# A change to a kernel

A Trainium2 kernel in raw Bass. Each change is traced through the code before it is run; then its result is given, and at the end why.

## The inputs

From the reference program:

~~~python
D_MODEL = 1024
BATCH = 1
SEQ = 256
DEPTH = 1
CHUNK = 64
Q_BLOCK = 2 * CHUNK
HEAD_DIM = 64
CONV_CH = 256
CONV_W = 3
SB_HEADS = 6
FOX_HEADS = 6
SB_DIM = SB_HEADS * HEAD_DIM
FOX_DIM = FOX_HEADS * HEAD_DIM
D_MIX = CONV_CH + SB_DIM + FOX_DIM
D_IN = 3 * CONV_CH + 3 * SB_DIM + 3 * FOX_DIM + FOX_HEADS
N_MOD = 6
N_EXPERTS = 32
TOP_K = 4
D_EXPERT = D_MODEL
SWIGLU_ALPHA = 1.702
SWIGLU_LIMIT = 7.0
EPS = 1e-6
DEPTH_2 = 2
MIX_WIDTH = D_MODEL
A_HEADS = 4
A_HEAD_DIM = MIX_WIDTH // 2 // A_HEADS
A_WIDTH = A_HEADS * A_HEAD_DIM
B_HEADS = 4
B_HEAD_DIM = MIX_WIDTH // 2 // B_HEADS
B_WIDTH = B_HEADS * B_HEAD_DIM
IN_AB = A_WIDTH + 2 * B_WIDTH
CONV_WIDTH = 31
POOL_WINDOWS = (2, 4, 8, 16)
C_GROUPS = len(POOL_WINDOWS)
C_GROUP_DIM = D_MODEL // C_GROUPS
D_FF = int(math.ceil((8 * D_MODEL / 3) / 256) * 256)
N_EVEN = (DEPTH_2 + 1) // 2
N_ODD = DEPTH_2 // 2
RMS_EPS = 1e-6
LN_EPS = 1e-5
_drawn_inputs = setup_inputs
def setup_inputs(seed=0):
    out = dict(first_inputs(seed))
    for name, value in second_inputs(seed + 1).items():
        if name != "x":
            out[name + "_2"] = value
    return out
def setup_inputs(seed=0):
    import zlib
    import numpy as np
    out = dict(_drawn_inputs(seed))
    spreads = {}
    factors = {'sb_q_g': 5.083,
     'sb_k_g': 5.719,
     'fox_q_g': 5.285,
     'fox_k_g': 4.293,
     'router_b': 2.956,
     'b_mlp1': 23.988,
     'b_mlp2': 30.008,
     'conv_b_2': 4.16,
     'conv_ln_b_2': 7.661}
    for name, (base, spread) in spreads.items():
        noise = np.random.default_rng([zlib.crc32(name.encode()), seed]).standard_normal(out[name].shape)
        drawn = base * np.exp(spread * noise) if base else spread * noise
        out[name] = __import__('jax').numpy.asarray(drawn.astype(out[name].dtype))
    for name, factor in factors.items():
        out[name] = (out[name] * factor).astype(out[name].dtype)
    return out
~~~

## The kernel

This version passes the check below. Parts that the changes do not touch are left out, as marked.

~~~python
from contextlib import ExitStack
import numpy as np
import concourse.bass as bass
from concourse import mybir
F32 = mybir.dt.float32
F32R = mybir.dt.float32r
I32 = mybir.dt.int32
ALU = mybir.AluOpType
ACT = mybir.ActivationFunctionType
AX = mybir.AxisListType.X
NRING = 16
SCRATCH = 4096
UNIT = 2048
NEXP = 32
CAP = 64
MORE = 32
LIMIT = CAP + MORE
NFF = 22
BIG = 1.0e30
C_IE, C_T1, C_T2, C_MS, C_CM, C_ONE, C_IOTA, C_END = 0, 384, 512, 640, 768, 1152, 1280, 1408
ROWS = ["norm1_g", "norm2_g", "out_norm_g", "mix0", "mix1", "ffn0", "ffn1"]
RID = {n: i for i, n in enumerate(ROWS)}
GAIN = {"mix0": "mix0", "ffn0": "ffn0", "ffn1": "ffn1"}
CB, CC, CU, SQ, SK, SV, FQ, FK, FV, FL = 0, 256, 512, 768, 1152, 1536, 1920, 2304, 2688, 3072
IN_COLS = [SQ, SK, FV, FQ, FK, SV]
IN_WIDE = [384, 384, 390, 384, 384, 384, 384, 384]
IN_BANKS = [(0, 1), (4, 5), (2, 6), (0, 1), (2, 0), (1, 2), (0, 1), (2, 0)]
PIECES = [(b, kp) for kps in ((0, 1), (2, 3)) for b in range(3) for kp in kps]
PIECES += [(b, kp) for b in range(3, 8) for kp in range(4)]
AT_PIECE = {bk: n for n, bk in enumerate(PIECES)}
HEADS = [range(4), range(4, 6)]
AB = (0, 2, 1, 3)
NPT = 13
YB = (5, 6, 7, 4)
OUT_K = (2, 3, 4, 5, 0, 1, 6, 7)
OUT_KK = (1, 2, 0, 3)
YL_AT = (0, 6, 2, 5, 1, 3, 4, 7)
Y_PARTS = {"sb": (2, 3), "fox": (4, 5, 6, 7), "conv": (0, 1)}
def constants():
    p = np.arange(128)[:, None]
    c = np.arange(128)[None, :]
    t = np.zeros((128, C_END), np.float32)
    t[:, C_IE:C_IE + 384] = (np.arange(384)[None, :] == p + 128)
    t[:, C_T1:C_T1 + 128] = (p <= c)
    t[:, C_T2:C_T2 + 128] = (p > c)
    t[:, C_MS:C_MS + 128] = (p < c)
    causal = np.where(c <= p, 0.0, -BIG)
    t[:, C_CM:C_CM + 128] = causal
    t[:, C_CM + 256:C_CM + 384] = causal
    t[:, C_ONE:C_ONE + 128] = 1.0
    t[:, C_IOTA:C_IOTA + 128] = c % CAP + 1
    return t
def dft_tables():
    def cs(n, scale):
        k = (np.arange(n)[:, None] * np.arange(n)[None, :]) % n
        a = 2.0 * np.pi * k / n
        return np.cos(a) * scale, np.sin(a) * scale
    c2, s2 = cs(256, 1.0 / 16.0)
    c1, s1 = cs(128, 128.0 ** -0.5)
    out = np.zeros((128, 896), np.float32)
# ... lines 61 to 71 left out
        lo = np.clip(pos - w // 2, 0, 256)
        hi = np.clip(pos - w // 2 + w, 0, 256)
# ... lines 74 to 83 left out
    def tick(self, name=None):
        self.n += 1
        if name is not None:
            self.counts[name] = (self.key, self.n)
        return self.sem, 1
# ... lines 89 to 93 left out
LOADS = ["c", "const", "const2", "cumr", "x", "rows", "ab", "fb", "rb", "cw", "cwr", "vr", "gq", "rw", "ab2", "b1", "b2", "ps", "final", "out", "again", "w1_6", "w1_7"]
# ... lines 95 to 111 left out
def ring_order():
# ... lines 113 to 123 left out
    order += [("abc", c) for c in AB] + [("abr", kk) for kk in range(2)] + [("dft",), ("fm",)]
# ... lines 125 to 130 left out
    units, uses, prior, at = {}, [0] * NRING, [None] * NRING, 0
# ... lines 132 to 143 left out
        before = [prior[s]]
        prior[s] = name
# ... lines 146 to 153 left out
def build(nc, I, out, counts, counting):
    with ExitStack() as ctx:
# ... lines 156 to 159 left out
        ring = ctx.enter_context(nc.sbuf_tensor("ring", [128, NRING * UNIT], F32))
# ... lines 161 to 166 left out
        sig = {f"{e}_{s}": Signal(f"{e}_{s}", sem(f"s_{e}_{s}"), counts)
# ... lines 168 to 173 left out
        def done(name):
            if counting and name not in counts:
                return sig["pe_ada"].sem, 1
            key, n = counts[name]
            return sig[key].sem, n
# ... lines 179 to 182 left out
        def landed(name):
            if name in (("w1", 0, 6), ("w1", 0, 7)):
                return s_load[f"w1_{name[2]}"], 16
            s, n, _ = units[held(name)[0]]
# ... lines 187 to 273 left out
        lf, lg, cum = (sm(12).rearrange("p (t h) -> p t h", t=2) for _ in range(3))
# ... lines 275 to 344 left out
        LIN, GLU, SIG = [v1(o_mr, 512), v1(o_mr + 512, 512)], v1(o_mr + 1024, 512), v1(o_qk + 2048, 512)
# ... lines 346 to 421 left out
        def piece(st, n):
            if st == "in":
                name, bufs = ("in", PIECES[n][0], PIECES[n][1] // 2), in_bufs
            elif st == "out":
                name, bufs = ("out", OUT_K[n] // 2), out_bufs
            elif st == "ab":
                name, bufs = ("abc", AB[n // 2]) if n < 8 else ("abr", n // 2 - 4), ab_bufs
            else:
                l = int(st[-1])
                name = (("gate", "up")[n % 4 // 2], l, n // 4) if n < 2 * NFF else ("down", l, (n - 2 * NFF) // 2)
                bufs = ffn_bufs
            hi, lo = bufs[n % len(bufs)]
            m = OUT_K[n] % 2 if st == "out" else n % 2
            if name[0] == "in":
                c = 2 * IN_WIDE[name[1]]
                src = unit(name)[:, c * m:c * m + c].rearrange("p (k n) -> p k n", k=2)
                hi, lo = (w[:, 0:c].rearrange("p (k n) -> p k n", k=2) for w in (hi, lo))
            elif name[0] in ("abc", "gate", "up"):
                src = rows_of(name, 8)[:, :, m * 128:(m + 1) * 128]
                hi, lo = (w.rearrange("p (k n) -> p k n", k=8) for w in (hi, lo))
            elif name[0] == "abr":
                src = rows_of(name, 4)[:, 2 * m:2 * m + 2, :]
                hi, lo = (w.rearrange("p (k n) -> p k n", k=2) for w in (hi, lo))
            else:
                src = rows_of(name, 2)[:, m, :]
# ... lines 447 to 452 stand in the diff
                    "out": lambda: ("out", 2 * OUT_KK.index(name[1]) + 1),
                    "abc": lambda: ("ab", 2 * AB.index(name[1]) + 1),
                    "abr": lambda: ("ab", 9 + 2 * name[1]),
                    "gate": lambda: (f"ffn{name[1]}", 4 * name[2] + 1),
                    "up": lambda: (f"ffn{name[1]}", 4 * name[2] + 3),
                    "down": lambda: (f"ffn{name[1]}", 2 * NFF + 2 * name[2] + 1),
                }[kind]()
                return [(st, "lo", n)]
            if kind == "w1":
                return [("w1", name[1], name[2] + wide(name)), ("w1b", name[1], (0, 1, 2, 2)[name[2] // 2])]
            if kind == "w2":
                return [("w2", name[1], name[2] + wide(name)), ("w2b", name[1])]
            if kind == "dft":
                return [("width", 3)]
            if kind == "outab" and name[1] == 2:
                return [("outab", 3)]
            return [name]
        def mm3(pe, o, lh, ll, rh, rl, first, last):
            pe.matmul(o, lh, rh, start=first, stop=False)
            pe.matmul(o, lh, rl, start=False, stop=False)
            return pe.matmul(o, ll, rh, start=False, stop=last)
        def skip(e, s, n0):
# ... lines 475 to 479 left out
        def _(pe):
# ... lines 481 to 488 left out
            def turn(src, m, bank, name):
                for k in (2 * m, 2 * m + 1):
                    for i in range(2):
                        o = (k % 2) * 256 + i * 128
                        t = pe.transpose(PS[:, bank, o:o + 128], src(i, k), ident)
# ... lines 494 to 507 left out
            def mod_turned(h):
                b, v = MODS[h]
                o = 3 * h, 16 - 16 * h
                pe.wait_ge(*done(f"mod {'AB'[h]}"))
# ... lines 512 to 514 left out
                t.then_inc(*P.tick(f"mod {'AB'[h]} turned"))
# ... lines 516 to 542 left out
            def project(*pieces):
                for n in pieces:
                    b, kp = PIECES[n]
                    w = IN_WIDE[b]
                    _, hi, lo, _, _ = piece("in", n)
# ... lines 548 to 749 left out
            def out_tile(n, i, ns):
                _, hi, lo, _, _ = piece("out", n)
                k = OUT_K[n]
                c = slice(512 * ns, 512 * ns + 512)
# ... lines 754 to 1046 left out
            def expert(e, here):
# ... lines 1048 to 1050 left out
                for m in range(2, 8):
# ... lines 1052 to 1087 left out
                    if more and m == 5:
# ... lines 1089 to 1095 left out
                        then = pe.value_load(cnt[0:1, e + 1:e + 2], min_val=0, max_val=256)
                    if more and m == 6:
                        if b < 7 and e:
                            pe.wait_ge(*done(("xgt", b + 1, q)))
                        second_gather(e + 1, then > CAP)
# ... lines 1101 to 1107 left out
                if more:
# ... lines 1109 to 1115 left out
                    second_start(e + 1, then > CAP)
# ... lines 1117 to 1149 left out
                return then if more else None
# ... lines 1151 to 1168 left out
            with pe.If(over > LIMIT):
                then = here
                for e in range(NEXP - 6, NEXP):
                    then = expert(e, then)
# ... lines 1173 to 1202 left out
            with pe.Else():
                for Q, n in counted:
                    Q.n = n
                then = here
                for e in range(NEXP - 6, NEXP):
                    then = expert(e, then)
# ... lines 1209 to 1230 left out
            for n in range(8):
                c = 2 * AB[n // 2] + n % 2
                _, hi, lo, _, _ = piece("ab", n)
                pe.wait_ge(*done(("ab", "lo", n)))
# ... lines 1235 to 1239 left out
                t.then_inc(*P.tick(("ab", "used", n)))
                if n == 0:
                    vectors_turned()
            for u in range(4):
                _, hi, lo, _, _ = piece("ab", 8 + u)
                pe.wait_ge(*done(("ab", "lo", 8 + u)))
# ... lines 1246 to 1250 left out
                t.then_inc(*P.tick(("ab", "used", 8 + u)))
# ... lines 1252 to 1293 left out
            def some(gen, n=1):
                for _ in range(n):
# ... lines 1296 to 1329 left out
            part = out_ab(0)
            some(part)
            spread_roots(0)
            some(part, 2)
            part = out_ab(1)
            some(part)
            centre(1)
            for i in range(2):
                for ns in range(2):
                    some_out_ab(i, ns, range(3, 4))
                    if (i, ns) == (0, 1):
                        spread_sums(1)
            pe.wait_ge(*landed(("outab", 2)))
            pe.wait_ge(*done(("yc", 0)))
            some_out_ab(0, 0, range(4, 6))
            spread_roots(1)
            some_out_ab(0, 1, range(4, 6))
            some_out_ab(1, 0, range(4, 6))
            pe.wait_ge(*landed(("outab", 3)))
            pe.wait_ge(*done(("yc", 1)))
            for ns in range(2):
                some_out_ab(0, ns, range(6, 8))
            some_out_ab(1, 0, range(6, 8))
# ... lines 1353 to 1359 stand in the diff
                    bg, bu = [(gu, gu + 1), (gu + 2, gu + 3)][j % 2]
                    for bank in (bg, bu):
                        for m in range(2):
                            n = 4 * j + 2 * (bank == bu) + m
                            _, hi, lo, _, _ = piece(st, n)
                            pe.wait_ge(*done((st, "lo", n)))
                            if bank == bg and m == 0 and j >= 2:
                                pe.wait_ge(*done((st, "gated", j - 2)))
                            for k in range(8):
                                if n == 0 and k % 2 == 0:
                                    turned_ready(st, k)
                                t = mm3(pe, PS[:, bank, m * 256:(m + 1) * 256], hi[:, k, :], lo[:, k, :], HTH[:, k, :],
                                        HTL[:, k, :], k == 0, k == 7)
                            t.then_inc(*P.tick((st, "used", n)))
                def down(k, i, ns):
                    _, hi, lo, _, _ = piece(st, 2 * NFF + k)
                    pe.wait_ge(*done((st, "lo", 2 * NFF + k)))
                    return mm3(pe, PS[:, 4 - gu + 2 * i + ns, :], FTH[:, k, i * 128:(i + 1) * 128],
                               FTL[:, k, i * 128:(i + 1) * 128], hi[:, ns * 512:(ns + 1) * 512],
                               lo[:, ns * 512:(ns + 1) * 512], k == 0, k == NFF - 1)
                for k in range(NFF - 4):
                    if k % 2 == 0:
                        pe.wait_ge(*done((st, "f", k // 2)))
                    for i, ns in LAST:
                        t = down(k, i, ns)
                    t.then_inc(*P.tick((st, "used", 2 * NFF + k)))
                pe.wait_ge(*done((st, "f", NFF // 2 - 1)))
                for ks in ((NFF - 4, NFF - 3), (NFF - 2, NFF - 1)):
                    for ns in range(2):
                        for k in ks:
                            t = down(k, 0, ns)
# ... lines 1391 to 1398 stand in the diff
            pt = unit(("pool",)).rearrange("p (g b n) -> p g b n", g=4, b=2)
            pm = unit(("pmap",)).rearrange("p (g e) -> p g e", g=8)
            def pool_over(i):
                pe.wait_ge(*done(("pool scaled", i)))
                c = slice(0, 256) if i == 0 else slice(120, 256)
                for k in range(8):
                    o = (k % 2) * 256
                    t = pe.matmul(PS[:, 4 + k // 2, o + c.start:o + c.stop], X[:, i, k * 128:(k + 1) * 128],
                                  pt[:, k // 2, i, c], start=i == 0 and k % 2 == 0, stop=i == 1 and k % 2 == 1)
# ... lines 1408 to 1415 stand in the diff
                for g in range(4):
                    b = 2 * i + g // 2
                    pe.wait_ge(*done(("pooled", g)))
                    for c in range(2):
                        t = pe.matmul(PS[:, b, (g % 2) * 256:(g % 2) * 256 + 256],
                                      HT[:, 2 * g + c, i * 128:(i + 1) * 128], pm[:, 2 * g + c, :],
                                      start=c == 0, stop=c == 1)
                    if g % 2:
# ... lines 1424 to 1430 stand in the diff
            def lo(st, n):
                src, h, l, _, _ = piece(st, n)
                dve.wait_ge(*done((st, "hi", n)))
                dve.tensor_tensor(l, src, h.bitcast(F32), ALU.subtract).then_inc(*V.tick((st, "lo", n)))
            def mod_done(b, bank):
                last = {"A": ("modA", 3), "B": ("modB", 3), 1: ("ada", 1, 7), 2: ("scale2", 3), 3: ("gate2", 3)}
                at = {"A": 0, "B": 2, 1: 1, 2: 2, 3: 0}[b]
                dve.wait_ge(*done(last[b]))
                dve.tensor_tensor(modr[:, at, :], PS[:, bank, :], modr[:, at, :], ALU.add).then_inc(*V.tick(f"mod {b}"))
            def a1s1(h):
                v, ks = MODS[h][1], slice(4 * h, 4 * h + 4)
                dve.wait_ge(*done(f"mod {'AB'[h]} turned"))
                dve.scalar_tensor_tensor(out=a1[:, ks], in0=v[:, 1, :], scalar=1.0, in1=gcol[:, ks, RID["norm1_g"]],
                                         op0=ALU.add, op1=ALU.mult).then_inc(*V.tick(f"a1 {'AB'[h]}"))
                dve.tensor_copy(s1[:, ks], v[:, 0, :]).then_inc(*V.tick(f"s1 {'AB'[h]}"))
            def h_part(*ks):
                for k in ks:
                    dve.wait_ge(*done(("xT", k // 2)))
                    dve.wait_ge(*done(f"s1 {'AB'[k // 4]}"))
                    dve.tensor_scalar(hT[:, k, :], xT[:, k, :], a1[:, k:k + 1], s1[:, k:k + 1], ALU.mult,
                                      ALU.add).then_inc(*V.tick(("hT", k)))
            def h_low(*ks):
                for k in ks:
                    dve.wait_ge(*done(("hTH", k)))
                    dve.wait_ge(*done(("hT", k)))
                    dve.tensor_tensor(hTL[:, k, :], hT[:, k, :], hTH[:, k, :].bitcast(F32), ALU.subtract).then_inc(
# ... lines 1457 to 1471 left out
            dve.tensor_tensor(S_, halves[:, :, 0, :], halves[:, :, 1, :], ALU.add).then_inc(*V.tick("S"))
# ... lines 1473 to 1489 left out
            dve.wait_ge(s_load["ab"], 96)
# ... lines 1491 to 1549 left out
            def log_forget():
                dve.wait_ge(*done("lg"))
                dve.scalar_tensor_tensor(out=lf, in0=fl, scalar=0.0, in1=lg, op0=ALU.min, op1=ALU.subtract).then_inc(
# ... lines 1553 to 1561 left out
            def sb_beta(g):
                dve.wait_ge(*done(("sp", g)))
                dve.scalar_tensor_tensor(out=SLB[g], in0=Z[g], scalar=0.0, in1=SL[g], op0=ALU.min,
                                         op1=ALU.subtract).then_inc(*V.tick(("beta", g)))
            def sb_log(g):
                dve.wait_ge(*done(("beta", g)))
                dve.tensor_tensor(SL[g], SLB[g], Z[g], ALU.subtract).then_inc(*V.tick(("sl", g)))
# ... lines 1569 to 1616 left out
            def y_sum(name, src, g0, n):
                dve.wait_ge(*done(("y squares", name)))
                dve.tensor_reduce(gr[:, :, g0:g0 + n], src.rearrange("p t (h d) -> p t h d", d=64), AX, ALU.add).then_inc(
# ... lines 1620 to 1728 left out
            def y_low(*ks):
                for k in ks:
                    o, g = (k % 2) * 256, gk("out_norm_g")(k)
                    dve.wait_ge(*done(("yH", k | 1)))
                    dve.scalar_tensor_tensor(out=yL(k)[:, :], in0=PS[:, YB[k // 2], o:o + 256], scalar=g,
                                             in1=yH[:, k, :].bitcast(F32), op0=ALU.mult, op1=ALU.subtract).then_inc(
# ... lines 1735 to 1784 left out
            def h_rest(i, c0, c1):
                dve.wait_ge(*done(("HH", i)))
                for c in range(2):
                    dve.scalar_tensor_tensor(out=apart(HL[:, i, :], c0, c1)[:, :, c, :], in0=pairs(X[:, i, :], c0, c1)[:, :, c, :],
                                             scalar=rr[i], in1=apart(HH[:, i, :].bitcast(F32), c0, c1)[:, :, c, :],
                                             op0=ALU.mult, op1=ALU.subtract).then_inc(*V.tick(("HL", i)))
# ... lines 1791 to 1824 left out
            def slots(Q, out, src, name):
                dve.tensor_tensor(out, CT(C_IOTA, out.shape[3]).rearrange("p (t q z) -> p t q z", t=1, q=1).to_broadcast(
                    [128, 2, out.shape[2], out.shape[3]]), src.rearrange("p t (q o) -> p t q o", o=1).to_broadcast(
# ... lines 1828 to 1869 left out
            def glu(Q, s, b, nb, gs, after, n_in, n_hid, n_sig, n_out, o=0, turn=0):
                c = slice(o, o + 256 * nb)
                L, G = LIN[s][:, c], GLU[:, c]
                if turn:
                    U = PF[:, 512 * b:512 * (b + nb)].rearrange("p (a q two) -> p q a two", q=turn, two=2)
                    GO, LO = (w.rearrange("p (q a) -> p q a", q=turn) for w in (G, L))
                else:
                    U = PS[:, b:b + nb, :].rearrange("p b (n two) -> p b n two", two=2)
                    GO, LO = (w.rearrange("p (b n) -> p b n", b=nb) for w in (G, L))
# ... lines 1879 to 1882 left out
                dve.scalar_tensor_tensor(out=L, in0=L, scalar=1.0, in1=G, op0=ALU.add, op1=ALU.mult).then_inc(
# ... lines 1884 to 1888 left out
            def ob(tick, s, bank, after, n_f, n_h, n_l):
# ... lines 1890 to 1892 left out
                dve.tensor_tensor(OBL[s], OBF, OBH[s].bitcast(F32), ALU.subtract).then_inc(*tick(n_l))
# ... lines 1894 to 1904 left out
            def xgt2(Q, x, nz, after, name):
                dve.wait_ge(*done(after))
                for n, (m, op) in enumerate(((a2, ALU.mult), (sh2, ALU.add))):
                    src = x if n else PS[:, 2, 0:8 * nz].rearrange("p (k z) -> p k z", k=8)
                    if n:
                        dve.wait_ge(*Q.now())
                    dve.tensor_tensor(x, src, m.rearrange("p (k o) -> p k o", o=1).to_broadcast([128, 8, nz]),
# ... lines 1912 to 1929 left out
            for e in range(NEXP):
# ... lines 1931 to 1952 left out
                if more:
# ... lines 1954 to 1959 left out
                    then = dve.value_load(cnt[0:1, e + 1:e + 2], min_val=0, max_val=256)
                    with dve.If(then > CAP):
# ... lines 1962 to 1991 left out
                here = then
# ... lines 1993 to 2030 left out
            def add(i, ns, src, after, name):
                xs = X[:, i, ns * 512:(ns + 1) * 512]
                dve.wait_ge(*done(after))
                dve.tensor_tensor(xs, xs, src, ALU.add).then_inc(*V.tick((name, i, ns)))
# ... lines 2035 to 2040 left out
                dve.tensor_scalar(rb[i], sqs[i][0], 1.0 / 1024, 1e-6, ALU.mult, ALU.add).then_inc(*V.tick(("rb", l, i)))
            def normed(l, i):
                scale(l, i)
                for n, c in enumerate((slice(0, 256 << (1 - i)), slice(256 << (1 - i), 1024))):
                    dve.tensor_scalar(XN[:, i, c], X[:, i, c], rr[i], None, ALU.mult).then_inc(*V.tick(("normed", l, i, n)))
            def low(l, i, qs):
                for q, b, ks in turns(l, i):
                    if q in qs:
                        dve.wait_ge(*done(("HTH", l, i, q)))
                        for k in ks:
                            c = slice(128 * i, 128 * i + 128)
                            t = dve.scalar_tensor_tensor(out=HTL[:, k, c], in0=turn_at(b, k, l, i),
                                                         scalar=gk(GAIN[l])(k), in1=HTH[:, k, c].bitcast(F32),
                                                         op0=ALU.mult, op1=ALU.subtract)
                        t.then_inc(*V.tick(("HTL", l, i, q)))
            for i in range(2):
                dve.wait_ge(*done(("acc", NEXP - 2, i)))
                dve.wait_ge(*done(("acc2", NEXP - 1)))
                dve.wait_ge(*done(("a acc", NEXP - 1, 2, i)))
                for ns in range(2):
                    add(i, ns, PS[:, 4 * i + ns, :], ("back", NEXP - 1, i), "x2")
                if i == 0:
                    base("mix0", 0)
# ... lines 2064 to 2070 stand in the diff
            low("mix0", 1, [2, 3])
            lo("ab", 1)
            dve.wait_ge(*done("taps turned"))
            dve.tensor_copy(v1(o_cw2, 124), PS[:, 7, 0:124]).then_inc(*V.tick())
            dve.wait_ge(*done("vectors turned"))
            dve.tensor_copy(v1(o_cw2 + 124, 12), PS[:, 6, 0:12]).then_inc(*V.tick("vectors"))
            dve.scalar_tensor_tensor(out=CMX, in0=ones, scalar=-1.0 / 128, in1=ident, op0=ALU.mult, op1=ALU.add).then_inc(
                *V.tick("centring"))
            def u_of(h):
                dve.wait_ge(*done(("g sigmoid", h)))
                dve.wait_ge(*done("u zeroed"))
                dve.tensor_tensor(uT[:, 2 * h:2 * h + 2, 15:271], PS[:, h, :].rearrange("p (c n) -> p c n", c=2),
                                  SGm[:, 2 * h:2 * h + 2, :], ALU.mult).then_inc(*V.tick(("u", h)))
            def taps(h):
                last = [("u", h), ("u", h)]
                for w in range(31 - NPT):
                    for m in range(2):
                        c = 2 * h + m
                        dve.wait_ge(*done(last[m]))
                        last[m] = ("tap", h, w, m)
                        if w == 0:
                            dve.tensor_scalar(cp(c), uT[:, c, 0:256], cw2[:, c, 0:1], cb2[:, c:c + 1], ALU.mult,
                                              ALU.add).then_inc(*V.tick(last[m]))
# ... lines 2094 to 2101 left out
            def some(gen, n):
                for _ in range(n):
# ... lines 2104 to 2121 left out
            for n in range(2, 6):
                lo("ab", n)
            u_of(0)
            t0, t1 = taps(0), taps(1)
            lo("ab", 6)
            some(t0, 1)
            for n in range(7, 10):
                lo("ab", n)
                some(t0, 2)
            u_of(1)
            lo("ab", 10)
            some(t0, 2)
            lo("ab", 11)
# ... lines 2135 to 2157 left out
            low("ffn0", 0, [0])
            add(1, 1, PS[:, 7, :], ("outab", 3), "x3")
            low("ffn0", 0, [1])
            normed("ffn0", 1)
            low("ffn0", 1, range(4))
            def ffn(l, n):
                st, gu = f"ffn{l}", 4 - 4 * l
                for j in range(NFF // 2):
                    while n < 4 * j + 8:
                        lo(st, n)
                        n += 1
                    bg, bu = [(gu, gu + 1), (gu + 2, gu + 3)][j % 2]
                    o = (j % 2) * 512
                    sg, tmp = SGF[:, o:o + 512], TA[:, o:o + 512]
                    h = FTH[:, 2 * j:2 * j + 2, :].rearrange("p c n -> p (c n)")
                    l_ = FTL[:, 2 * j:2 * j + 2, :].rearrange("p c n -> p (c n)")
                    dve.wait_ge(*done((st, "sigmoid", j)))
                    dve.tensor_tensor(sg, sg, PS[:, bg, :], ALU.mult).then_inc(*V.tick())
                    dve.wait_ge(*V.now())
                    dve.tensor_tensor(tmp, sg, PS[:, bu, :], ALU.mult).then_inc(*V.tick((st, "gated", j)))
                    dve.wait_ge(*done((st, "fh", j)))
                    dve.tensor_tensor(l_, tmp, h.bitcast(F32), ALU.subtract).then_inc(*V.tick((st, "f", j)))
                while n < 3 * NFF:
                    lo(st, n)
                    n += 1
            V = sig["dve_ffn0"]
            ffn(0, 2)
            pt = unit(("pool",)).rearrange("p (g b n) -> p g b n", g=4, b=2)
            def pool_scaled(i):
                scale("pool", i)
                if i == 0:
                    dve.wait_ge(*landed(("pool",)))
                w = pt[:, :, i, :] if i == 0 else pt[:, :, i, 120:256]
                dve.tensor_scalar(w, w, rr[i], None, ALU.mult).then_inc(*V.tick(("pool scaled", i)))
            for i in range(2):
                for ns in range(2):
                    add(i, ns, PS[:, 2 * i + ns, :], ("ffn0", "down", i, ns), "x4")
                base("pool", i)
                pool_scaled(i)
            lo("ffn1", 0)
            V = sig["dve_pool"]
            for g in (1, 3):
                dve.wait_ge(*done(("pool",) if g == 3 else ("pool mm", g)))
                dve.tensor_copy(HT[:, 2 * g:2 * g + 2, :].rearrange("p c n -> p (c n)"), PS[:, 4 + g, :]).then_inc(
                    *V.tick(("pooled", g)))
            add(0, 0, PS[:, 0, :], ("mixed1", 0, 0), "x5")
            add(0, 1, PS[:, 1, :], ("mixed1", 0, 1), "x5")
            base("ffn1", 0)
            add(1, 0, PS[:, 2, :], ("mixed1", 1, 0), "x5")
            normed("ffn1", 0)
            add(1, 1, PS[:, 3, :], ("pmap",), "x5")
            base("ffn1", 1)
            normed("ffn1", 1)
            low("ffn1", 0, [0])
            low("ffn1", 1, [0, 1])
            low("ffn1", 0, [1])
            low("ffn1", 1, [2, 3])
            lo("ffn1", 1)
            V = sig["dve_ffn1"]
            ffn(1, 2)
# ... lines 2218 to 2225 left out
            for ns in range(2):
                c = slice(512 * ns, 512 * ns + 512)
# ... lines 2228 to 2235 left out
        def _(act):
            S = sig["act_ada"]
            def hi(st, n):
                src, h, _, name, nb = piece(st, n)
                act.wait_ge(*landed(name))
                if n >= nb:
                    act.wait_ge(*done((st, "used", n - nb)))
                act.activation(h, src, ACT.Copy).then_inc(*S.tick((st, "hi", n)))
# ... lines 2244 to 2259 left out
            def h_high(*ks):
                for k in ks:
                    act.wait_ge(*done(("xT", k // 2)))
                    act.wait_ge(*done(f"s1 {'AB'[k // 4]}"))
# ... lines 2264 to 2335 left out
            def y_square(name, dst, src, *after):
                for a in after:
                    act.wait_ge(*done(a))
                act.activation(dst, src, ACT.Square).then_inc(*S.tick(("y squares", name)))
# ... lines 2340 to 2432 left out
            def square2(i, ns):
                c = slice(512 * ns, 512 * ns + 512)
# ... lines 2435 to 2498 left out
            for e in range(NEXP):
# ... lines 2500 to 2503 left out
                if more:
# ... lines 2505 to 2508 left out
                    then = act.value_load(cnt[0:1, e + 1:e + 2], min_val=0, max_val=256)
# ... lines 2510 to 2513 left out
                else:
                    for h in range(2):
                        c = slice(256 * h, 256 * h + 256)
# ... lines 2517 to 2534 left out
                here = then
# ... lines 2536 to 2556 left out
                    act.wait_ge(*S.now())
                act.activation(rs[:, 4:5], eps, ACT.Sqrt).then_inc(*S.tick())
            def squares(l, name, i):
                for ns in range(2):
                    c = slice(512 * ns, 512 * ns + 512)
                    act.wait_ge(*done((name, i, ns)))
                    act.activation(XS[:, i, c], X[:, i, c], ACT.Square, accum_out=sqs[i][ns]).then_inc(
                        *S.tick(None if ns else ("sq", l, i)))
                    if ns:
                        act.wait_ge(*S.now())
                        act.wait_ge(*done(("rb", l, i)))
                        act.activation(rr[i], sqs[i][1], ACT.Sqrt, scale=1.0 / 1024, bias=rb[i]).then_inc(
                            *S.tick(("sd", l, i)))
                    yield
            def both(l, name, i):
                for _ in squares(l, name, i):
                    pass
            def high(l, i, qs):
                for q, b, ks in turns(l, i):
                    if q in qs:
                        act.wait_ge(*done(("n turned", l, i, q)))
                        for k in ks:
                            t = act.activation(HTH[:, k, 128 * i:128 * i + 128], turn_at(b, k, l, i), ACT.Copy,
# ... lines 2580 to 2588 stand in the diff
            high("mix0", 1, [2, 3])
            hi("ab", 1)
            def sigmoid_table():
                act.wait_ge(*S.now())
                act.activation(rs[:, 4:5], eps, ACT.Sigmoid).then_inc(*S.tick())
            def g_sigmoid(h):
                act.wait_ge(*done(("ab", "used", 4 * h + 3)))
                act.activation(pair(SGm, h), PS[:, 2 + h, :], ACT.Sigmoid).then_inc(*S.tick(("g sigmoid", h)))
            sigmoid_table()
            for n in range(2, 6):
                hi("ab", n)
            g_sigmoid(0)
            def shifted(h):
                act.wait_ge(*done(("u", h)))
                for w in range(NPT):
                    at = 31 - NPT + w
                    q = h * (NPT - 1) + w - 1
                    if w and q >= 8:
                        act.wait_ge(*done(("tapped", (q - 8) // (NPT - 1), (q - 8) % (NPT - 1) + 1)))
                    for m in range(2):
                        c = 2 * h + m
                        o = tap_buf(h, w)[:, 256 * m:256 * m + 256] if w else PC[:, c, :]
                        t = act.activation(o, uT[:, c, at:at + 256], ACT.Copy, scale=cw2[:, c, at:at + 1])
                    t.then_inc(*S.tick(("shifted", h, w)))
                    yield
            def some(gen, n):
                for _ in range(n):
                    next(gen, None)
            part = shifted(0)
            for n in range(6, 10):
                hi("ab", n)
                some(part, 2)
            g_sigmoid(1)
            hi("ab", 10)
            some(part, 1)
            hi("ab", 11)
# ... lines 2625 to 2627 left out
            act.wait_ge(*done(("ab", "used", 11)))
# ... lines 2629 to 2696 left out
            high("ffn0", 0, [0, 1])
            next(part)
            high("ffn0", 1, range(4))
            def ffn(l, n):
                st, gu = f"ffn{l}", 4 - 4 * l
                for j in range(NFF // 2):
                    while n < 4 * j + 8:
                        hi(st, n)
                        n += 1
                    o = (j % 2) * 512
                    sg, tmp = SGF[:, o:o + 512], TA[:, o:o + 512]
                    act.wait_ge(*done((st, "used", 4 * j + 3)))
                    if j >= 2:
                        act.wait_ge(*done((st, "f", j - 2)))
                    act.activation(sg, PS[:, gu + 2 * (j % 2), :], ACT.Sigmoid).then_inc(*S.tick((st, "sigmoid", j)))
                    act.wait_ge(*done((st, "gated", j)))
                    act.activation(FTH[:, 2 * j:2 * j + 2, :].rearrange("p c n -> p (c n)"), tmp, ACT.Copy).then_inc(
                        *S.tick((st, "fh", j)))
                while n < 3 * NFF:
                    hi(st, n)
                    n += 1
            S = sig["act_ffn0"]
            ffn(0, 2)
# ... lines 2720 to 2731 left out
            high("ffn1", 0, [0])
            high("ffn1", 1, [0, 1])
            high("ffn1", 0, [1])
            high("ffn1", 1, [2, 3])
            S = sig["act_ffn1"]
            ffn(1, 2)
# ... lines 2738 to 2745 left out
        def _(pool):
            G = sig["pool_front"]
            def small(n, dst, src):
                pool.dma_start(dst, src).then_inc(s_load[n], 16)
# ... lines 2750 to 2754 left out
            for q in range(2):
                small("ab", modr[64 * q:64 * q + 1, 0:3:2, :],
# ... lines 2757 to 2762 left out
            for q in range(4):
                small("ab", modr[32 * q:32 * q + 1, 1, :], I["b_ada"][:, 2048 + 512 * q:2560 + 512 * q])
# ... lines 2765 to 2769 left out
            pool.memset(v1(o_hT, 1536), 0.0).then_inc(*G.tick("KZ blank"))
            pool.wait_ge(*done("mod A turned"))
            pool.memset(modr[:, 0, :], 0.0).then_inc(*G.tick("mod 0 zeroed"))
            pool.wait_ge(*done("mod B turned"))
            pool.memset(modr[:, 2, :], 0.0).then_inc(*G.tick("mod 2 zeroed"))
# ... lines 2775 to 2779 left out
            pool.wait_ge(*G.now())
            pool.memset(KZ[64:66, 0:6:2, :], 1.0).then_inc(*G.tick())
            pool.memset(KZ[0:2, 1:6:2, :], 1.0).then_inc(*G.tick("KZ zeroed"))
# ... lines 2783 to 2788 left out
            pool.memset(QZ[64:66, 0:6:2, :], 1.0).then_inc(*G.tick())
            pool.memset(QZ[0:2, 1:6:2, :], 1.0).then_inc(*G.tick("QZ ones"))
# ... lines 2791 to 2793 left out
            def strict(g, after, name):
# ... lines 2795 to 2797 left out
                pool.tensor_tensor(d, d, CT(C_MS).rearrange("p (b n) -> p b n", b=1).to_broadcast(
                    [128, 2 * len(HEADS[g]), 128]), ALU.mult).then_inc(*G.tick(name))
            def tapped(g):
# ... lines 2801 to 2803 left out
                for w in range(3):
                    pool.tensor_tensor(vw[g][w], PJ[:, :, CC + 128 * g:CC + 128 * g + 128],
                                       cwb[:, w:w + 1, 128 * g:128 * g + 128].to_broadcast([128, 2, 128]),
                                       ALU.mult).then_inc(*G.tick(("vw", g)))
# ... lines 2808 to 2816 left out
            def y_norm(seg, after, name):
                c0, n, g0 = seg
                pool.wait_ge(*done(("y rec", after)))
                for i in range(2):
                    rb = gr[:, i, g0:g0 + n].rearrange("p (g o) -> p g o", o=1).to_broadcast([128, n, 64])
                    pool.wait_ge(*done(("fo", i)))
                    pool.tensor_tensor(Y[:, i, g0 * 64:(g0 + n) * 64].rearrange("p (g d) -> p g d", d=64),
                                       PJ[:, i, c0:c0 + n * 64].rearrange("p (g d) -> p g d", d=64), rb,
                                       ALU.mult).then_inc(*G.tick(name))
            y_norm(segs[1], "sb", "Y sb")
            y_norm(segs[0], "conv 1", "Y conv")
            pool.wait_ge(*done("Y conv"))
            for j in range(4):
                small("b1", B1raw[32 * j:32 * j + 32, :], I["b_mlp1"][0][:, j // 2 * 1024:j // 2 * 1024 + 1024])
            pool.wait_ge(*done(("out", "used", 5)))
            for g in range(2):
                small("b2", B2[64 * g:64 * g + 32, :], I["b_mlp2"][0][:, 512 * g:512 * g + 512])
            pool.wait_ge(*done("B1H"))
            for g in range(2):
                p0 = 32 + 64 * g
                pool.tensor_tensor(B1S[p0:p0 + 32, :], B1raw[p0:p0 + 32, :], B1S[p0:p0 + 32, :].bitcast(F32),
                                   ALU.subtract).then_inc(*G.tick("B1S"))
            pool.wait_ge(*done(("HH", 1)))
            upper = v1(o_P + 2048, 512)
            pool.wait_ge(*done(("x1", 1, 1)))
            pool.wait_ge(*done(("rec", "n2", 1)))
            pool.wait_ge(*done("B1S"))
            pool.tensor_tensor(upper, X[:, 1, 512:1024], rr[1].to_broadcast([128, 512]), ALU.mult).then_inc(
                *G.tick("upper scaled"))
            pool.wait_ge(*done("upper scaled"))
            pool.wait_ge(*done(("HH", 1)))
            for c in range(2):
# ... lines 2849 to 2854 stand in the diff
                for w in range(1, NPT):
                    pool.wait_ge(*done(("shifted", h, w)))
                    if w == 1:
                        pool.wait_ge(*done(("shifted", h, 0)))
                    else:
                        pool.wait_ge(*done(("tapped", h, w - 1)))
                    pool.tensor_tensor(pair(PC, h), pair(PC, h), tap_buf(h, w), ALU.add).then_inc(*G.tick(("tapped", h, w)))
            pool.wait_ge(*done(("outab", 3)))
            small("ps", PSC, I["pool_scale_2"][0:1, :].to_broadcast([128, 1024]))
            pm = unit(("pmap",)).rearrange("p (g c e) -> p g c e", g=4, c=2)
            pool.wait_ge(s_load["ps"], 16)
            pool.wait_ge(*landed(("pmap",)))
            for g in range(4):
                for c in range(2):
                    pool.tensor_scalar(pm[:, g, c, :], pm[:, g, c, :], gk("mix1")(2 * g + c), None, ALU.mult).then_inc(
                        *G.tick())
            pool.wait_ge(*G.now())
            for g in range(4):
                for c in range(2):
                    pool.tensor_tensor(pm[:, g, c, :], pm[:, g, c, :], PSC[:, 256 * g:256 * g + 256], ALU.mult).then_inc(
                        *G.tick("map scaled"))
            pool.wait_ge(*done(("pmap",)))
            small("final", FG, I["final_g_2"].rearrange("(a n) -> a n", a=1).to_broadcast([128, 1024]))
        @block.sync
        def _(sp):
            def fill(name, view, src):
                s, _, before = units[name]
# ... lines 2882 to 2884 left out
                sp.dma_start(view(ring[:, s * UNIT:(s + 1 + wide(name)) * UNIT]), src).then_inc(s_slot[s], 16)
# ... lines 2886 to 2888 left out
            def small(n, dst, src):
                sp.dma_start(dst, src).then_inc(s_load[n], 16)
# ... lines 2891 to 2902 left out
            def mod_half(part, k):
                for c in range(2):
                    rows = I["w_ada"][0][256 * k + 128 * c:256 * k + 128 * c + 128, 0:2048]
                    fill((part, k), lambda u: u[:, 1024 * c:1024 * c + 1024].rearrange("p (q n) -> p q n", q=2),
                         rows.rearrange("p (q h n) -> p h q n", q=2, h=2)[:, "AB".index(part[-1]), :, :])
# ... lines 2908 to 2965 left out
            for c in AB:
                fill_rows(("abc", c), I["w_in_ab_2"][0], 0, 8, 512 + 256 * c, 256)
# ... lines 2968 to 2986 left out
            for hf in range(2):
                c = slice(512 * hf, 512 * hf + 512)
# ... lines 2989 to 3005 left out
    arrays.update(const=constants(), dft=dft_tables(), pool=pool_tables())
# ... lines 3007 to 3012 left out
~~~

## The check

Each version is built for the chip and then run in the instruction-level simulator with its race detector on. The run must end, and the outputs must be finite and agree with the reference within bounds. A version can fail by a data race, a semaphore race, a deadlock, NaN or inf, wrong values, a read of memory that it has not written, or a refusal by the build. The simulator fills memory that was never written with NaN and refuses most reads of bytes that still belong to an earlier tile.

## Change 1, to the kernel above

~~~diff
--- before.py
+++ after.py
@@ -447,6 +447,8 @@
             return src, hi, lo, name, len(bufs)
         def emptied(name):
             kind = name[0]
+            if name == ("abc", AB[0]):
+                return [("ab", "lo", 0), ("ab", "lo", 1)]
             if kind in ("in", "out", "abc", "abr", "gate", "up", "down"):
                 st, n = {
                     "in": lambda: ("in", AT_PIECE[name[1], 2 * name[2] + 1]),
@@ -1353,7 +1355,7 @@
             some_out_ab(1, 1, range(4, 6))
             turned("ffn0", 0)
             some_out_ab(1, 1, range(6, 8))
-            def ffn(l, then):
+            def ffn(l):
                 st, gu = f"ffn{l}", 4 - 4 * l
                 turned(st, 1)
                 for j in range(NFF // 2):
@@ -1391,8 +1393,6 @@
                         if k == NFF - 1:
                             t.then_inc(*P.tick((st, "down", 0, ns)))
                 for ns in range(2):
-                    if ns:
-                        then()
                     for k in range(NFF - 4, NFF):
                         t = down(k, 1, ns)
                     t.then_inc(*P.tick((st, "down", 1, ns)))
@@ -1408,8 +1408,9 @@
                     if i and k % 2:
                         t.then_inc(*P.tick(("pool",) if k == 7 else ("pool mm", k // 2)))
             P = sig["pe_ffn0"]
-            ffn(0, lambda: pool_over(0))
+            ffn(0)
             P = sig["pe_pool"]
+            pool_over(0)
             pool_over(1)
             pe.wait_ge(*done("map scaled"))
             for i in range(2):
@@ -1424,7 +1425,7 @@
                         t.then_inc(*P.tick(("pmap",) if (i, g) == (1, 3) else ("mixed1", i, g // 2)))
             turned("ffn1", 0)
             P = sig["pe_ffn1"]
-            ffn(1, lambda: None)
+            ffn(1)
         @block.vector
         def _(dve):
             V = sig["dve_ada"]
@@ -2064,7 +2065,6 @@
             base("mix0", 1)
             normed("mix0", 0)
             normed("mix0", 1)
-            lo("ab", 0)
             low("mix0", 0, [0])
             low("mix0", 1, [0, 1])
             low("mix0", 0, [1])
@@ -2580,9 +2580,9 @@
                                                scale=gk(GAIN[l])(k))
                         t.then_inc(*S.tick(("HTH", l, i, q)))
             root_table()
+            hi("ab", 0)
             both("mix0", "x2", 0)
             both("mix0", "x2", 1)
-            hi("ab", 0)
             high("mix0", 0, [0])
             high("mix0", 1, [0, 1])
             high("mix0", 0, [1])
@@ -2849,6 +2849,9 @@
                 pool.tensor_tensor(apart(HL[:, 1, :], 512, 1024)[:, :, c, :], pairs(upper, 0, 512)[:, :, c, :],
                                    apart(HH[:, 1, :].bitcast(F32), 512, 1024)[:, :, c, :], ALU.subtract).then_inc(
                     *G.tick("HL upper"))
+            src, high, low, _, _ = piece("ab", 0)
+            pool.wait_ge(*done(("ab", "hi", 0)))
+            pool.tensor_tensor(low, src, high.bitcast(F32), ALU.subtract).then_inc(*G.tick(("ab", "lo", 0)))
             pool.wait_ge(*done(("HTL", "mix0", 1, 1)))
             pool.memset(v1(o_f + 1024, 4 * UP), 0.0).then_inc(*G.tick("u zeroed"))
             for h in range(2):
~~~

### Trace

1. The diff, hunk by hunk.
 - `emptied`: for `("abc", AB[0])`, that is `("abc", 0)`, it returns `("ab","lo",0)` and `("ab","lo",1)` instead of only the latter.
 - PE `ffn(l, then)` loses its callback, and the call between the two `down 1` halves goes.
 - PE: `pool_over(0)` moves after `ffn(0)` and after `P = sig["pe_pool"]`. It touches PSUM banks 4 to 7.
 - PE: `ffn(1)` loses its empty callback.
 - DVE: `lo("ab", 0)` is removed.
 - ACT: `hi("ab", 0)` moves from after the two `both("mix0", "x2", i)` calls to just after `root_table()`.
 - Pool: after "HL upper", it waits for `("ab","hi",0)`, subtracts into the low buffer and ticks `("ab","lo",0)` on G, which is `pool_front`.

2. Ring release. `AB = (0, 2, 1, 3)`, so pieces 0 and 1 both read the unit `("abc", 0)`. The general entry gives `2 * AB.index(0) + 1 = 1`, so it waits for `lo 1` only. That covered piece 0 while DVE did both in order. Would a refill now overtake Pool's read? The new entry names `lo 0` too, and `lo 0` itself waits on `hi 0`, so ACT's read is covered as well. Returning two names is already done for `w1` and `w2`. The names in the list are both produced: `lo 0` by Pool, `lo 1` by DVE's `lo("ab", 1)`. The fill's loop at lines 2882 to 2884 is left out, but two-entry lists already reach it.

3. Who ticks `("ab","lo",0)`? DVE no longer does; Pool does, once. `tick` stores `(self.key, self.n)` under the name, so `done` gives the `pool_front` semaphore and its count. PE's `pe.wait_ge(*done(("ab", "lo", n)))` at n = 0 therefore waits on Pool. For n = 1, 2 ... 11 DVE still ticks. The later counts of V and G shift by one, and `counts` is filled by the counting build, so no number is written by hand.

4. Semaphore race on `pool_front`? Pool's increments all come from one engine; the two "HL upper" ticks precede the new one and "u zeroed" follows it. The Trainium skill gives GpSimd's queue as strict FIFO per Q7 core and completion as requiring all eight cores, so the count reached includes the subtraction. No other engine is seen to increment G.

5. Operand legality on Pool. For `abc`, `src` is `rows_of(name, 8)[:, :, 0:128]`, with shape [128, 8, 128]; hi and lo are rearranged as `p (k n) -> p k n` with k = 8. All three shapes agree at 1024 elements. The sources are ring and working buffers in SBUF, so the ban on GpSimd in PSUM is not touched. The form `tensor_tensor(x, a, b.bitcast(F32), ALU.subtract)` is used on Pool for `B1S`, whose own `bitcast(F32)` shows an fp32r output. The names `high` and `low` shadow nothing printed in the Pool block.

6. Data dependence of the low half. Pool needs `src` landed and `high` written. `pool.wait_ge(*done(("ab", "hi", 0)))` gives both, because `hi` begins with `act.wait_ge(*landed(name))`. PE's piece 0 reads hi and lo after `lo 0`, hence after `hi 0`.

7. Buffer reuse afterwards. With nb buffer pairs, the second user of pair 0 is piece nb. `hi` waits `("ab","used",nb-nb)` when `n >= nb`, and DVE's `lo` waits that `hi`. PE ticked used 0 only after waiting for Pool's `lo 0`. So DVE's later write into that low buffer is ordered after Pool's write and PE's reads, although the engines now differ.

8. First write of the hi and lo buffers. Formerly ACT wrote `hi 0` after waiting for `("x2", i, ns)`, which DVE ticks after `("back", NEXP - 1, i)`; DVE wrote `lo 0` after its own adds. Both new writes drop those waits. Could buffer pair 0 be bytes that the last expert still uses (LIN, GLU, OBH, OBL), or the `XS` scratch that ACT's squares now write after `hi 0`? The definition of `ab_bufs` and most offsets are in left-out lines. Nothing printed places pair 0 on them. What remains ahead is ACT's own expert work, `landed` for a ring unit whose former tenant was emptied, and on Pool the waits through `("HH", 1)`. This stays an open risk, not a shown fault.

9. Deadlock around the moved hi. ACT at `hi 0` waits for the first `abc` fill. That fill waits for earlier ring tenants to be emptied, which are loads ahead of it in ring order. Does any expert step need ACT's mix0 squares? Those feed `rb`, `sd` and `normed`, all after x2. So ACT's earlier wait holds up nothing that the fill needs. Pool reaches its wait after norm2's work and does nothing for the experts in the printed lines between "HL upper" and "u zeroed". PE waits `lo 0` after the turned mix0 part. "u zeroed" waits `("HTL","mix0",1,1)`, a DVE signal that does not depend on `lo 0`. No cycle appears.

10. DVE neighbours. Removing `lo("ab", 0)` removes one wait, on `("ab","hi",0)`. Next comes `low("mix0", 0, [0])`, which has its own `("HTH", l, i, q)` wait; then `lo("ab", 1)` waits `hi 1`. ACT issues `hi 1` after `hi 0`, with the four `high` calls between. Nothing else printed on DVE read piece 0's high or low half.

11. `pool_over(0)` moved. For l = 0, `gu = 4`, so gate and up use banks 4 to 7 and `down` uses `0 + 2i + ns`, banks 0 to 3. `pool_over` writes `4 + k // 2`, banks 4 to 7, with start at i = 0 and even k. It still precedes `pool_over(1)`, whose odd k stops and ticks, so accumulation order holds. Does changing P before it change ticks? Ticks are under `if i and k % 2`, so i = 0 emits none. Its wait, `("pool scaled", 0)`, needs only `down 0` and earlier work. DVE's `add(1, ...)` waits `("ffn0","down",1,ns)`, which PE now ticks without first waiting for Pool scaling. That only loosens PE.

12. X and the pool unit. `pool_over(0)` now runs later and reads `X[:, 0, :]` and `pt[.., 0, ..]`. The next writer of `X[:, 0, :]` is the x5 add after `("mixed1", 0, 0)`, which PE ticks after `pool_over(1)`. DVE's scaling for i = 1 writes `pt[:, :, 1, 120:256]`, a disjoint part. The `pooled` copies wait on `pool_over(1)`'s ticks. The reads are safe.

13. Weighing. Every dependence visible in the text is re-established: release by the two-name `emptied`, hi before lo by Pool's wait, lo before use by PE's wait. The riskiest new access is the early write of pair 0 by ACT and Pool, without the x2 waits. For the low half, its later readers are closed by `pe.wait_ge(*done(("ab", "lo", n)))`; its earlier tenants are in unseen lines. If it fails, a data race there is the likeliest form. The forecast is a pass.

Verdict before the run: it passes the check (chance of passing: 63 in 100).

### Result

The version passed the check. It also gave the right result on a Trainium2 chip.

## Why change 1 passed

A near version failed with a data race:

~~~text
RaceCondition: Single-core race (core 0)
WRITE(ring) without proper synchronization with prior op READ(ring) which is Pool instruction #83, but this WRITE is only synchronized with Pool instructions through #82. The current op is SDMA packets on HWDGE queue of SP (qSPDynamicHW) engines 0,1,2,3,4,5,6,7,8,9,10,11,12,13,14,15 (#270 on engine 0).
Prior Instruction I-36754 :  PL TensorTensor wait:S[s_act_mix]>=2 out=[dt.float32r@wm01_100_set:[[1024, 128], [1, 1024]]] in=[dt.float32@ring_set+28672:[[32768, 128], [256, 8], [1, 128]], dt.float32@wm00_99_set:[[1024, 128], [1, 1024]]] op=AluOpType.subtract  update:S[s_pool_front]++1
[cut]
~~~

From that version to this one:

~~~diff
--- before.py
+++ after.py
@@ -33,5 +33,4 @@
 NPT = 13
 YB = (5, 6, 7, 4)
-POOL_COLS = (slice(0, 136), slice(120, 256))
 OUT_K = (2, 3, 4, 5, 0, 1, 6, 7)
 OUT_KK = (1, 2, 0, 3)
@@ -449,4 +448,6 @@
         def emptied(name):
             kind = name[0]
+            if name == ("abc", AB[0]):
+                return [("ab", "lo", 0), ("ab", "lo", 1)]
             if kind in ("in", "out", "abc", "abr", "gate", "up", "down"):
                 st, n = {
@@ -1400,5 +1401,5 @@
             def pool_over(i):
                 pe.wait_ge(*done(("pool scaled", i)))
-                c = POOL_COLS[i]
+                c = slice(0, 256) if i == 0 else slice(120, 256)
                 for k in range(8):
                     o = (k % 2) * 256
@@ -2187,5 +2188,5 @@
                 if i == 0:
                     dve.wait_ge(*landed(("pool",)))
-                w = pt[:, :, i, POOL_COLS[i]]
+                w = pt[:, :, i, :] if i == 0 else pt[:, :, i, 120:256]
                 dve.tensor_scalar(w, w, rr[i], None, ALU.mult).then_inc(*V.tick(("pool scaled", i)))
             for i in range(2):
~~~

The easiest break is the ring slot of `("abc", 0)`. Before the change DVE did both `lo("ab", 0)` and `lo("ab", 1)` in that order on one queue and one semaphore, so waiting for `("ab", "lo", 1)` also covered piece 0's read. Now Pool reads piece 0 in `pool.tensor_tensor(low, src, high.bitcast(F32), ALU.subtract)`, and DVE's `lo 1` waits only for ACT's `hi 1`, which says nothing about Pool.

The line that keeps it right is `return [("ab", "lo", 0), ("ab", "lo", 1)]`. With it the refill waits for Pool's own tick.

The near version lacked that entry. Its message names the pair: a WRITE(ring) by SDMA packets on SP's queue, and the READ(ring) of I-36754, Pool #83, a subtract that updates `s_pool_front`. The write was synchronized with Pool only through #82, one instruction short.

The deciding rule is from the code and the message: a slot may be refilled only when the engine that issues the refill is ordered after the reads of every engine that reads it, as by waiting for their signals, directly or through others. The Trainium skill agrees that engines run independently and are ordered only by semaphores.

The trace in hindsight. Step 2 decided it: it asked whether a refill could overtake Pool's read, and closed that with the two-name `emptied`, exactly what the near version's message tests. Steps 3, 6 and 7 complete the chain through `hi 0`, `lo 0` and PE's `used 0`.

Step 8 rested on left-out lines about `ab_bufs`; the pass shows that the detector found no conflict in the early writes, and the message shows hi and lo under their own names, `wm00_99_set` and `wm01_100_set`. Step 9 also leaned on unseen fill and PE lines; the run ended, so no deadlock arose there. The chip's right result is reported separately.

To carry over. When one piece of work on a shared buffer moves to another engine, check that the refill of that buffer waits for the new engine's own signal, or for a signal whose engine had waited for that one, directly or through others, since a later signal from the old engine that has not waited so no longer covers it.
